# A change to a kernel

A Trainium2 kernel in raw Bass. Each change is traced through the code before it is run; then its result is given, and at the end why.

## The inputs

From the reference program:

~~~python
D_MODEL = 1024
BATCH = 1
SEQ = 256
DEPTH = 2
GRID_W = 64
CTX_LEN = 256
ATTN_HEADS = 4
ATTN_HEAD_DIM = 64
ATTN_V_DIM = 2 * ATTN_HEAD_DIM
ATTN_WIDTH = ATTN_HEADS * ATTN_V_DIM
CONV_WIDTH = D_MODEL // 4
CONV_K = 3
POOL_WIDTH = D_MODEL // 4
POOL_WINDOWS = (2, 4, 8, 16)
POOL_GROUPS = len(POOL_WINDOWS)
POOL_GROUP_DIM = POOL_WIDTH // POOL_GROUPS
MIX_WIDTH = ATTN_WIDTH + CONV_WIDTH + POOL_WIDTH
D_FF = 2816
ROPE_BASE = 10000.0
Q_BLOCK = 128
N_MOD = 9
EPS = 1e-6
COL_SIZES = (ATTN_WIDTH, ATTN_WIDTH, ATTN_WIDTH, CONV_WIDTH, CONV_WIDTH, CONV_WIDTH, POOL_WIDTH)
COL_SPLITS = tuple(int(v) for v in np.cumsum(COL_SIZES)[:-1])
IN_COLS = sum(COL_SIZES)
kernel_name = "hymba_diffattn_conv_pool_macaron_dit"
_drawn_inputs = setup_inputs
def setup_inputs(seed: int = 0) -> dict:
    key = jax.random.key(seed)
    ks = jax.random.split(key, 20)
    def n(k, shape, s):
        return jax.random.normal(k, shape, jnp.float32) * s
    return {
        "x": n(ks[0], (BATCH, SEQ, D_MODEL), 1.0),
        "c": n(ks[1], (BATCH, D_MODEL), 1.0),
        "ctx": n(ks[2], (BATCH, CTX_LEN, D_MODEL), 1.0),
        "c_ctx": n(ks[3], (D_MODEL,), 1.0),
        "norm_w": 1.0 + n(ks[4], (DEPTH, 3, D_MODEL), 0.1),
        "w_mod": n(ks[5], (DEPTH, D_MODEL, N_MOD * D_MODEL), 0.5 * D_MODEL ** -0.5),
        "b_mod": n(ks[6], (DEPTH, N_MOD * D_MODEL), 0.02),
        "ffn1_w_gu": n(ks[7], (DEPTH, D_MODEL, 2 * D_FF), D_MODEL ** -0.5),
        "ffn1_w_down": n(ks[8], (DEPTH, D_FF, D_MODEL), D_FF ** -0.5),
        "ffn2_w_gu": n(ks[9], (DEPTH, D_MODEL, 2 * D_FF), D_MODEL ** -0.5),
        "ffn2_w_down": n(ks[10], (DEPTH, D_FF, D_MODEL), D_FF ** -0.5),
        "w_in": n(ks[11], (DEPTH, D_MODEL, IN_COLS), D_MODEL ** -0.5),
        "w_out": n(ks[12], (DEPTH, MIX_WIDTH, D_MODEL), MIX_WIDTH ** -0.5),
        "q_norm_w": 1.0 + n(ks[13], (DEPTH, ATTN_HEAD_DIM), 0.1),
        "k_norm_w": 1.0 + n(ks[14], (DEPTH, ATTN_HEAD_DIM), 0.1),
        "lambda_qk": n(ks[15], (DEPTH, 4, ATTN_HEAD_DIM), 0.1),
        "subln_w": 1.0 + n(ks[16], (DEPTH, ATTN_V_DIM), 0.1),
        "conv_w": n(ks[17], (DEPTH, CONV_K, CONV_WIDTH), CONV_K ** -0.5),
        "pool_w": n(ks[18], (DEPTH, POOL_GROUPS, POOL_GROUP_DIM, POOL_GROUP_DIM), POOL_GROUP_DIM ** -0.5),
        "pool_scale": 1.0 + n(ks[19], (DEPTH, POOL_WIDTH), 0.1),
    }
def setup_inputs(seed=0):
    import zlib
    import numpy as np
    out = dict(_drawn_inputs(seed))
    spreads = {}
    factors = {'q_norm_w': 5.227, 'k_norm_w': 5.438, 'lambda_qk': 8.0, 'pool_scale': 3.214}
    for name, (base, spread) in spreads.items():
        noise = np.random.default_rng([zlib.crc32(name.encode()), seed]).standard_normal(out[name].shape)
        drawn = base * np.exp(spread * noise) if base else spread * noise
        out[name] = __import__('jax').numpy.asarray(drawn.astype(out[name].dtype))
    for name, factor in factors.items():
        out[name] = (out[name] * factor).astype(out[name].dtype)
    return out
~~~

## The kernel

This version passes the check below. Parts that the changes do not touch are left out, as marked.

~~~python
import math
from contextlib import ExitStack
import numpy as np
import concourse.bass as bass
from concourse import mybir
from concourse.alu_op_type import AluOpType as ALU
F32, F32R = mybir.dt.float32, mybir.dt.float32r
ACT = mybir.ActivationFunctionType
AX = mybir.AxisListType
P = 128
D = 1024
DC = D // P
S = 256
T = 2 * S
DEPTH = 2
F_FF = 2816
FC = F_FF // P
H = 4
DH = 64
N_MOD = 9
# ... lines 21 to 25 left out
TILES = 8
BLK = TILES * P
RING = 5
SPL = 4
GU = 2 * FC
DN = FC
HALF = DN // 2
QKB, CB, VB, OB = 8, 8, 4, 8
VQ = QKB
CQ = VQ + VB
OQ = CQ + CB
STEPS = 2 * CB
C_SLOTS = (6, 7, 0, 1, 2, 3, 4, 5)
TAIL_CHUNKS = (6, 7, 4, 5, 0, 1, 2, 3)
FFN = GU + DN
MIX = VB + QKB + CB + OB
PER_LAYER = 2 * FFN + MIX
NB = DEPTH * PER_LAYER
HN = D // 2
PAIRS = DC // 2
UNITS = DEPTH * N_MOD * 2
UC = HN // P * 2
START_UNITS = 4
# ... lines 49 to 54 left out
DN_BANKS = ((0, 1, 2, 3), (4, 6, 7, 5))
FIRST = 3
FIRST_BANKS = ((0, 1, 2), (0, 1, 2), (5, 6, 7), (0, 1, 2), (0, 1, 2), (0, 1, 2))
# ... lines 58 to 65 stand in the diff
                  ("eps", 1), ("sel", 8), ("ones", P),
                  ("qw", DEPTH), ("kw", DEPTH), ("subln", DEPTH), ("conv", DEPTH * 2 * 3),
                  ("pscale", DEPTH * 2),
                  ("cos", S), ("sin", S), ("rcnt", 2 * S), ("halves", P),
                  ("ident", P), ("poolw", DEPTH * 2 * P), ("pick", 64)):
    COLS[_name] = (_at, _n)
    _at += _n
NCOL = _at
EARLY = COLS["qw"][0]
NLAM = DEPTH * 4 * DH
def program(nc, wstream, wmod, cols, x_t, out):
    with ExitStack() as ctx:
        def sb(name, shape, dt=F32):
# ... lines 79 to 115 stand in the diff
        hidden.close()
        wm0_place = ExitStack()
        wm0 = wm0_place.enter_context(nc.sbuf_tensor("wm0", [P, PAIRS, START_UNITS, 2, HN], F32))
        wm0_rows = wm0_place.enter_context(nc.sbuf_tensor("wm0_rows", [P, HN], F32))
        lamk = wm0_place.enter_context(nc.sbuf_tensor("lamk", [P, NLAM], F32))
        lamt = wm0_place.enter_context(nc.sbuf_tensor("lamt", [P, 2, DH], F32))
        wm0_place.close()
        kq = sb("kq", [P, 8, T])
        vt = sb("vt", [P, 4, T])
        cx = sb("cx", [P, 8, T])
# ... lines 126 to 132 stand in the diff
        difT = sb("difT", [P, 2, 4, P])
        of = sb("of", [P, 4, H, P])
        pad0 = sb("pad0", [P, 2, PW])
# ... lines 136 to 145 stand in the diff
            assert i + n <= COLS[name][1]
            return K[:, a:a + n]
        cols_in = sem("cols_in")
        x_in = sem("x_in")
        raw_in = [sem(f"raw_in{i}") for i in range(RING)]
        hi_done = sem("hi_done")
        lo_done = sem("lo_done")
        block_done = sem("block_done")
# ... lines 154 to 165 left out
        mod_col = sem("mod_col")
        part_done = sem("part_done")
        h_done = sem("h_done")
        sq_done = sem("sq_done")
        ssq_done = sem("ssq_done")
        stat_done = sem("stat_done")
        ln_done = sem("ln_done")
        rstd_done = sem("rstd_done")
# ... lines 174 to 176 left out
        silu_done = sem("silu_done")
        mul_done = sem("mul_done")
        ah_done = sem("ah_done")
        al_done = sem("al_done")
# ... lines 181 to 208 left out
        pool_mm = sem("pool_mm")
        dve_step = sem("dve_step")
        lam_in = sem("lam_in")
# ... lines 212 to 223 stand in the diff
            return width(m) // S
        ADDED = DC - 1
        def staggered(m):
            return 0 < m < 5
        JOINT = DC // 2
# ... lines 229 to 232 left out
        PART0 = {0: 0, 1: 7, 2: 11, 3: 18, 5: 25}
        def h_count(m, d, s):
            late = (JOINT if m != 1 else 0) + JOINT * s
            return H0[m] + d + 1 + (late if m < 4 and d >= JOINT else 0)
# ... lines 237 to 240 left out
        def stat_count(m, s):
            return ST0[m] + 1 + (s if staggered(m) else 0)
# ... lines 243 to 270 left out
        def _(sp):
            sp.dma_start(K[:, 0:EARLY], cols[:, 0:EARLY]).then_inc(cols_in, 16)
# ... lines 273 to 280 left out
            for n in range(NB):
                if n >= RING:
                    sp.wait_ge(block_done, n - RING + 1)
                sp.dma_start(raw[:, n % RING, :], wstream[n]).then_inc(raw_in[n % RING], 16)
# ... lines 285 to 292 left out
        def _(pool):
            u0 = START_UNITS * PAIRS
            for c in range(2):
                pool.dma_start(wm[:, c, :, :].rearrange("p a n -> p (a n)"), wmod[u0 + c]).then_inc(wm_in[c], 16)
# ... lines 297 to 325 left out
        def _(act):
            def split(n):
                act.wait_ge(raw_in[n % RING], 16 * (n // RING + 1))
                if n >= SPL:
                    act.wait_ge(block_done, n - SPL + 1)
                act.activation(whi[:, n % SPL, :, :].rearrange("p a b -> p (a b)"), raw[:, n % RING, :], ACT.Copy)\
                    .then_inc(hi_done, 1)
            def split_next(n):
                if n + SPL < NB:
                    split(n + SPL)
            def silu(f, j, n0, w):
                act.wait_ge(block_done, n0 + 2 * j + 2)
                if FC * f + j >= 2:
                    act.wait_ge(mul_done, FC * f + j - 1)
                act.activation(sil[:, j % 2, 0:w], ps[:, gu_bank(f, 2 * j), 0:w], ACT.Silu).then_inc(silu_done, 1)
            def hidden_high(f, j, w):
                act.wait_ge(mul_done, FC * f + j + 1)
                act.activation(ah[:, j * T:j * T + w], af[:, j % 2, 0:w], ACT.Copy).then_inc(ah_done, 1)
            def ffn(l, st):
                f = 2 * l + (st == 2)
                n0 = PER_LAYER * l + (0 if st == 0 else FFN + MIX)
                m = 3 * l + st
                w = width(m)
                for j in range(FC):
                    split_next(n0 + 2 * j)
                    if j:
                        hidden_high(f, j - 1, w)
                    split_next(n0 + 2 * j + 1)
                    silu(f, j, n0, w)
# ... lines 355 to 392 stand in the diff
                a, b = (0, width(m)) if s is None else (s * S, s * S + S)
                q = s or 0
                if m > 0:
                    act.wait_ge(h_done, h_count(m - 1, d, q))
                elif d == 0:
                    act.wait_ge(x_in, 16)
                if d >= 2:
                    act.wait_ge(ssq_done, add_count(m, d - 2, q))
                elif m > 0:
                    act.wait_ge(stat_done, ST0[m])
                act.activation(sq[:, d % 2, a:b], h[:, d, a:b], ACT.Square).then_inc(sq_done, 1)
            def root(m, s):
                a, g = slice(s * S, (s + 1) * S), 2 * m + s + 1
                act.wait_ge(stat_done, stat_count(m, s))
                act.activation(lnv[:, a], ps[:, STAT_BANK[m], a], ACT.Ln, bias=col("eps"), scale=1.0 / D)\
                    .then_inc(ln_done, 1)
                act.wait_ge(ln_done, g)
                act.activation(rstd[:, a], lnv[:, a], ACT.Exp, scale=-0.5).then_inc(rstd_done, 1)
            def high(m, s, d):
                l, st = divmod(m, 3)
                g = xstep(m, d, s)
                act.wait_ge(xt_done, g)
                act.activation(xh[:, d, s * S:(s + 1) * S], xt[:, (g - 1) % 4, :], ACT.Identity,
                               bias=modc[:, N_MOD * l + 3 * st, d, s:s + 1]).then_inc(xh_done, 1)
            def boundary(m, n):
                for d in range(JOINT, DC):
                    square(m, d, 0)
                split(n)
                root(m, 0)
                for d in range(DC):
                    high(m, 0, d)
                    if d == 2:
                        split(n + 1)
                    if d == 5:
                        split(n + 2)
                for d in range(JOINT, DC):
                    square(m, d, 1)
                split(n + 3)
                root(m, 1)
                for d in range(DC):
                    high(m, 1, d)
            def mixer(l):
# ... lines 435 to 437 left out
                def lnexp(c):
# ... lines 439 to 442 left out
                    act.activation(lnk[:, 0:wid(c)], ps[:, stat_bank(c), 0:wid(c)], ACT.Ln, bias=col("eps"),
                                   scale=1.0 / DH).then_inc(lnk_done, 1)
# ... lines 445 to 449 left out
                for b in range(QKB):
                    split_next(n0 + b)
                    act.wait_ge(block_done, n0 + b + 1)
                    act.activation(kq[:, b, 0:wid(b)], ps[:, b % 4, 0:wid(b)], ACT.Copy).then_inc(evac, 1)
# ... lines 454 to 460 left out
                def unit_exp(k):
# ... lines 462 to 467 left out
                    for b in range(2):
                        for j in range(len(hds)):
                            keys = slice(j * wk, (j + 1) * wk)
                            ins = act.activation(prob[:, u % 2, b, keys], ps[:, 2 * (u % 2) + b, keys], ACT.Exp,
                                                 bias=nmax[:, u % 2, b, j:j + 1],
# ... lines 473 to 491 left out
                def tile_rstd(t, p):
# ... lines 493 to 505 left out
                    act.activation(rq[:, g % 2, :], lnk[:, :], ACT.Exp, scale=-0.5).then_inc(orstd, 1)
                def chunk_high(k):
                    c = TAIL_CHUNKS[k]
                    act.wait_ge(y_done, 4 * l + k + 1)
                    act.activation(xh[:, c, 0:w], cx[:, c, 0:w], ACT.Copy).then_inc(ch_done, 1)
                def tile_high(t):
                    act.wait_ge(os_done, TB[l] + t + 1)
                    act.activation(xh[:, 0:H, t * P:(t + 1) * P], of[:, t, :, :], ACT.Copy).then_inc(yh_done, 1)
# ... lines 514 to 519 left out
                act.wait_ge(block_done, n0 + CQ)
                for t in sorted(range(4), key=value_copied):
                    act.activation(vt[:, t, :], ps[:, 4 + t, :], ACT.Copy).then_inc(evac, 1)
# ... lines 523 to 543 left out
                split_next(n0 + OQ - 1)
                tile_high(0)
                tile_high(1)
                chunk_high(3)
# ... lines 548 to 570 stand in the diff
            for d in range(DC):
                square(0, d)
            split(0)
            split(1)
            root(0, 0)
            root(0, 1)
            for d in range(DC):
                high(0, 0, d)
                if d == 5:
                    split(2)
            for d in range(DC):
                high(0, 1, d)
            split(3)
            act.wait_ge(lam_red, 1)
            act.activation(lamc[:, :, 2:4], lamc[:, :, 0:2], ACT.Exp).then_inc(lam_exp, 1)
# ... lines 586 to 594 stand in the diff
            def own(ins):
                steps[0] += 1
                ins.then_inc(dve_step, 1)
                dve.wait_ge(dve_step, steps[0])
            def split(n):
                dve.wait_ge(hi_done, n + 1)
                dve.tensor_tensor(wlo[:, n % RING, :, :].rearrange("p a b -> p (a b)"), raw[:, n % RING, :],
                                  whi[:, n % SPL, :, :].rearrange("p a b -> p (a b)").bitcast(F32), ALU.subtract)\
                    .then_inc(lo_done, 1)
            def split_next(n):
                if n + SPL < NB:
                    split(n + SPL)
            def mod_pair(u, p):
# ... lines 608 to 611 left out
                for r in range(2):
                    c = 2 * p + r
                    for v in range(2):
                        sc = cs[:, 2 * c + v:2 * c + v + 1]
                        src, acc = wm[:, p % 2, r, :], macc[:, v, :]
# ... lines 617 to 624 left out
            def mod_rows_out(f):
                dve.wait_ge(mod_sum, SET_ENDS[f])
                dve.tensor_copy(mrows[:, :], ps[:, ROWS_BANK, 0:P]).then_inc(mod_rows, 1)
            def mod_columns(f):
# ... lines 629 to 631 left out
                bias = col("b_mod", u0 * UC, n * UC).rearrange("p (u j v) -> p u j v", u=n, v=2)
                flat = modc[:, :, :, :].rearrange("p a b c -> p (a b c)")[:, u0 * UC:(u0 + n) * UC]
                dve.tensor_tensor(flat.rearrange("p (u j v) -> p u j v", u=n, v=2), turned, bias, ALU.add)\
                    .then_inc(mod_col, n)
            def hidden(f, j, w):
                dve.wait_ge(silu_done, FC * f + j + 1)
                dve.tensor_tensor(af[:, j % 2, 0:w], sil[:, j % 2, 0:w], ps[:, gu_bank(f, 2 * j + 1), 0:w], ALU.mult)\
                    .then_inc(mul_done, 1)
            def hidden_low(f, j, w):
                dve.wait_ge(ah_done, FC * f + j + 1)
                dst = slice(j * T, j * T + w)
                dve.tensor_tensor(al[:, dst], af[:, j % 2, 0:w], ah[:, dst].bitcast(F32), ALU.subtract)\
                    .then_inc(al_done, 1)
            def gate_columns(m):
                l, st = divmod(m, 3)
                dve.wait_ge(mod_col, 2 * (N_MOD * l + 3 * st + 3))
                own(dve.tensor_scalar(gcol[:, m, :, :], modc[:, N_MOD * l + 3 * st + 2, :, :],
                                      1.0 if st == 1 else 0.5, None, ALU.mult))
            def update(m, d, bank, s=None):
                for v in range(streams(m + 1)) if s is None else (s,):
                    ins = dve.scalar_tensor_tensor(h[:, d, v * S:(v + 1) * S], ps[:, bank, v * S:(v + 1) * S],
                                                   gcol[:, m, d, v:v + 1], h[:, d, v * S:(v + 1) * S],
                                                   ALU.mult, ALU.add)
                ins.then_inc(h_done, 1)
            def add_square(m, d, s=None):
                a, b = (0, width(m)) if s is None else (s * S, s * S + S)
                q = s or 0
                dve.wait_ge(sq_done, sq_count(m, d, q))
                if d == 0:
                    if m > 0:
                        dve.wait_ge(stat_done, ST0[m])
                    dve.tensor_copy(ssq[:, a:b], sq[:, 0, a:b]).then_inc(ssq_done, 1)
                else:
                    dve.wait_ge(ssq_done, add_count(m, d, q) - 1)
                    dve.tensor_tensor(ssq[:, a:b], ssq[:, a:b], sq[:, d % 2, a:b], ALU.add).then_inc(ssq_done, 1)
            def scale_columns(m):
                l, st = divmod(m, 3)
                dve.wait_ge(mod_col, 2 * (N_MOD * l + 3 * st + 2))
                own(dve.scalar_tensor_tensor(
                    acol[:, m, :, :].rearrange("p a b -> p (a b)"),
                    modc[:, N_MOD * l + 3 * st + 1, :, :].rearrange("p a b -> p (a b)"), 1.0,
                    col("norm_w", m * DC * 2, DC * 2), ALU.add, ALU.mult))
# ... lines 674 to 690 left out
            def norm_stream(m, s):
                for d in range(DC):
                    scaled(m, s, d)
                    if d >= 2:
                        low(m, s, d - 2)
                low(m, s, DC - 2)
                low(m, s, DC - 1)
            def part(m, d, s, n):
                k = d - JOINT
                if m != 1:
                    dve.wait_ge(h_done, H0[m] + JOINT + k + 1)
                if s == 0 or (m != 1 and d < DC - 1):
                    dve.wait_ge(part_done, PART0[m] + JOINT * s + k + 1)
                elif m == 1:
                    dve.wait_ge(block_done, n - TAIL + k + 1)
                else:
                    dve.wait_ge(block_done, n)
            def boundary(m, n, banks):
                for d in range(JOINT, DC):
                    part(m - 1, d, 0, n)
                    update(m - 1, d, banks[0][d % 4], 0)
                    if d > JOINT:
                        add_square(m, d - 1, 0)
                split(n)
                for d in range(DC):
                    scaled(m, 0, d)
                    if d >= 2:
                        low(m, 0, d - 2)
                    if d == 3:
                        split(n + 1)
                    if d == 6:
                        split(n + 2)
                low(m, 0, DC - 2)
                low(m, 0, DC - 1)
                for d in range(JOINT, DC):
                    part(m - 1, d, 1, n)
                    update(m - 1, d, banks[1][d % 4], 1)
                    if d > JOINT:
                        add_square(m, d - 1, 1)
                split(n + 3)
                norm_stream(m, 1)
            def ffn(l, st):
# ... lines 733 to 751 left out
                hidden_low(f, FC - 1, w)
                nd = n0 + GU
                for b in range(HALF - 1):
                    split_next(nd + b)
                    mods(GU + b)
                    if nu and b == ROWS_AT[f]:
                        mod_rows_out(f)
# ... lines 759 to 819 stand in the diff
                cw = COLS["conv"][0] + (2 * l + c) * 3
                u, y = cu[:, c, 0:ns, :], sv(c)
                dve.wait_ge(evac, EV[l] + CQ + 5 + c)
                dve.wait_ge(pads_zero, 2 * l + 1)
                own(dve.tensor_tensor(u[:, :, 1:S + 1], sv(c), sv(2 + c), ALU.mult))
                own(dve.tensor_scalar(y, u[:, :, 1:S + 1], K[:, cw + 1:cw + 2], None, ALU.mult))
                own(dve.scalar_tensor_tensor(y, u[:, :, 0:S], K[:, cw:cw + 1], y, ALU.mult, ALU.add))
                own(dve.scalar_tensor_tensor(y, u[:, :, 2:S + 2], K[:, cw + 2:cw + 3], y, ALU.mult, ALU.add))
            def conv_gate(l, c):
                w = ntile(l)
                dve.wait_ge(evac, EV[l] + CQ + 7 + c)
                dve.tensor_tensor(cx[:, 4 + c, 0:w], cx[:, c, 0:w], cx[:, 4 + c, 0:w], ALU.mult).then_inc(y_done, 1)
# ... lines 832 to 837 left out
            def pool_window(l, c, k):
                ns = ntile(l) // S
                src, dst = (pad0, pad1) if k % 2 == 0 else (pad1, pad0)
# ... lines 841 to 849 left out
            def pool_end(l, c):
                ns = ntile(l) // S
                u = cx[:, 6 + c, 0:ns * S].rearrange("p (s t) -> p s t", t=S)
                dve.tensor_tensor(u, cy[:, 0:ns, :], u, ALU.subtract).then_inc(pooled_done, 1)
# ... lines 854 to 861 left out
            def rope(l, b):
# ... lines 863 to 865 left out
                dve.scalar_tensor_tensor(kq[:, b, 0:wb], kq[:, b, 0:wb], col("kw", l) if b < 4 else qws[:, l:l + 1],
                                         rq[:, b % 2, 0:wb], ALU.mult, ALU.mult).then_inc(qk_used, 1)
# ... lines 868 to 871 left out
                dve.tensor_tensor(kq[:, b, 0:S], kq[:, b, 0:S], rot[:, :], ALU.add).then_inc(qk_ready, 1)
# ... lines 873 to 886 left out
            def mixer(l):
# ... lines 888 to 930 left out
                def tile_scale(t):
# ... lines 932 to 934 left out
                    dve.scalar_tensor_tensor(flat(of[:, t, :, :]), flat(of[:, t, :, :]), lamc[:, l, 6:7],
                                             rq[:, g % 2, :], ALU.mult, ALU.mult).then_inc(os_done, 1)
# ... lines 937 to 983 left out
                split_next(n0 + OQ - 1)
                for t in range(NT[l]):
                    tile_low(t)
# ... lines 987 to 1015 stand in the diff
                add_square(0, d)
            split(0)
# ... lines 1018 to 1022 left out
            bias = col("b_mod", 0, START_UNITS * UC).rearrange("p (u j v) -> p u j v", u=START_UNITS, v=2)
            flat = modc[:, :, :, :].rearrange("p a b c -> p (a b c)")[:, 0:START_UNITS * UC]
            dve.tensor_tensor(flat.rearrange("p (u j v) -> p u j v", u=START_UNITS, v=2), turned, bias, ALU.add)\
                .then_inc(mod_col, START_UNITS)
            dve.wait_ge(mod_col, START_UNITS)
# ... lines 1028 to 1035 left out
            norm_stream(0, 1)
            split(3)
            dve.wait_ge(lam_in, 16)
            lambda_sums()
            dve.wait_ge(cols2_in, 16)
            lambda_ends()
# ... lines 1042 to 1050 stand in the diff
                pe.matmul(out_ap, hi_w, hi_x, start=start, stop=False)
                pe.matmul(out_ap, hi_w, lo_x, start=False, stop=False)
                return pe.matmul(out_ap, lo_w, hi_x, start=False, stop=stop)
            def column_block(n, bank, a, b, last=True, between=None):
                pe.wait_ge(lo_done, n + 1)
# ... lines 1056 to 1060 left out
                if last:
                    ins.then_inc(block_done, 1)
                return ins
            def first_blocks(m, n):
                for s in range(streams(m)):
                    a, b = s * S, (s + 1) * S
                    last = s == streams(m) - 1
                    for c in range(DC):
                        pe.wait_ge(xl_done, xstep(m, c, s))
                        for q in range(2):
                            if c == 0:
                                pe.wait_ge(lo_done, n + q + 1)
                            ins = three(ps[:, FIRST_BANKS[m][q], a:b], whi[:, (n + q) % SPL, c, :],
                                        wlo[:, (n + q) % RING, c, :], xh[:, c, a:b], xl[:, c, a:b],
                                        c == 0, c == DC - 1)
                            if last and c == DC - 1:
                                ins.then_inc(block_done, 1)
# ... lines 1078 to 1132 stand in the diff
                for c in range(DC):
                    if c % 2 == 0 or c == DC - 1:
                        pe.wait_ge(wm0_in[(c + 1) // 2], 16)
                    for u in range(START_UNITS):
                        ins = pe.matmul(ps[32 * u:32 * u + 2, 5, :], cs[:, 2 * c:2 * c + 2],
# ... lines 1138 to 1153 left out
            def mod_turn(f):
                pe.wait_ge(mod_rows, f + 1)
                pe.transpose(ps[:, TURN_BANK, 0:P], mrows[:, :], col("ident", 0, P)).then_inc(mod_turned, 1)
            def norm_stat(m, s=None):
                a, b = (0, width(m)) if s is None else (s * S, s * S + S)
                q = s or 0
                pe.wait_ge(ssq_done, add_count(m, ADDED - 1, q))
                pe.matmul(ps[:, STAT_BANK[m], a:b], col("ones", 0, P), ssq[:, a:b], start=True, stop=False)
                pe.wait_ge(sq_done, sq_count(m, DC - 1, q))
                pe.matmul(ps[:, STAT_BANK[m], a:b], col("ones", 0, P), sq[:, (DC - 1) % 2, a:b], start=False, stop=True)\
                    .then_inc(stat_done, 1)
            def ffn(l, st):
# ... lines 1166 to 1170 left out
                F0 = FC * f
                first_blocks(m, n0)
                for i in range(GU // 4):
                    for e in range(FIRST if i == 0 else 0, 4):
                        if e % 2 == 0 and i:
                            pe.wait_ge(mul_done, F0 + 2 * i + e // 2 - 1)
# ... lines 1177 to 1179 left out
                def down(hf, b, order, banks, a=0, z=w, first=0, final=HALF - 1, parts=0):
                    n = n0 + GU + HALF * hf + b
                    pe.wait_ge(lo_done, n + 1)
                    for r, d in order:
                        if hf == 0 and b == 0 and r == 0:
                            pe.wait_ge(mul_done, F0 + FC - (d < 2))
                        src = (2 * b + r) * T
                        ins = three(ps[:, banks[d], a:z], whi[:, n % SPL, 4 * r + d, :],
                                    wlo[:, n % RING, 4 * r + d, :], ah[:, src + a:src + z], al[:, src + a:src + z],
                                    b == first and r == 0, b == final and r == 1)
                        if r == 1 and d < parts:
                            ins.then_inc(part_done, 1)
                    return ins
                by_row = [(r, d) for r in range(2) for d in range(4)]
                by_bank = [(r, d) for d in range(4) for r in range(2)]
                pairs = [(r, d) for g in range(2) for r in range(2) for d in (2 * g, 2 * g + 1)]
                for b in range(HALF):
                    pe.wait_ge(al_done, F0 + 2 * b + 2)
                    down(0, b, pairs if b == 0 else by_row, DN_BANKS[0]).then_inc(block_done, 1)
                    if nu == GU // 4 and b in (1, 5):
                        mod_sums(f, u0 + nu - 2 + b // 4)
                    if f == 0 and b == 8:
                        mod_sums(f, LATE_UNIT)
                    if nu and b == ROWS_AT[f] + 1:
                        mod_turn(f)
# ... lines 1205 to 1210 stand in the diff
                pe.wait_ge(h_done, H0[m] + JOINT)
                for b in range(main, HALF - 1):
                    down(1, b, by_row, DN_BANKS[0], 0, S, first=main)
                down(1, HALF - 1, by_bank, DN_BANKS[0], 0, S, first=main, parts=4)
                pe.wait_ge(h_done, H0[m] + 2 * JOINT)
                for b in range(main, HALF - 1):
                    down(1, b, by_row, DN_BANKS[1], S, T, first=main).then_inc(block_done, 1)
                    if b == main:
                        norm_stat(m + 1, 0)
                down(1, HALF - 1, by_bank, DN_BANKS[1], S, T, first=main, parts=3).then_inc(block_done, 1)
            def mixer(l):
# ... lines 1222 to 1240 left out
                def value_block(b):
                    n = n0 + VQ + b
                    pe.wait_ge(lo_done, n + 1)
# ... lines 1244 to 1250 left out
                    ins.then_inc(block_done, 1)
                us = units(l)
                def scores(k):
# ... lines 1254 to 1259 left out
                    for j, hd in enumerate(hds):
                        for b in range(2):
                            rows = slice(DH * b, DH * b + DH)
# ... lines 1263 to 1303 left out
                def half_block(p):
                    j, half = divmod(p, 2)
                    n = n0 + CQ + j
                    if half == 0:
                        pe.wait_ge(lo_done, n + 1)
# ... lines 1309 to 1314 left out
                    order = TAIL_CHUNKS if j == CB - 1 else range(DC)
# ... lines 1316 to 1318 left out
                    if half == 1:
                        ins.then_inc(block_done, 1)
                    elif j == CB - 1:
                        ins.then_inc(x_free, 1)
                def out_part(d, chunks, a, b, start=False, stop=False, last=False):
                    n = n0 + OQ + d
                    pe.wait_ge(lo_done, n + 1)
# ... lines 1326 to 1328 left out
                    if last:
                        ins.then_inc(block_done, 1)
# ... lines 1331 to 1362 left out
                for d in range(FIRST):
                    out_part(d, TAIL_CHUNKS[3:4], 0, w)
                pe.wait_ge(yl_done, TB[l] + NT[l])
                for d in range(FIRST):
                    out_part(d, range(4), w - S, w, stop=True, last=True)
                column_block(n0 + OQ + 3, 3, 0, w)
                if l == 1:
# ... lines 1370 to 1375 stand in the diff
                        if s == 1:
                            pe.wait_ge(h_done, h_count(m, d - 4, 0))
                        half = column_block(n0 + OQ + d, OUT_BANKS[s][d % 4], s * S, (s + 1) * S, last=False)
                        half.then_inc(block_done if s else part_done, 1)
                        if s == 1 and d == JOINT:
                            norm_stat(m + 1, 0)
            pe.wait_ge(cols_in, 16)
            norm_stat(0)
            mod_start()
# ... lines 1385 to 1393 stand in the diff
    a = a.transpose(3, 0, 2, 1, 4)
    return a.reshape(-1, P, BLK)
def kernel(x, c, ctx, c_ctx, norm_w, w_mod, b_mod, ffn1_w_gu, ffn1_w_down, ffn2_w_gu, ffn2_w_down,
# ... lines 1397 to 1467 left out
~~~

## The check

Each version is built for the chip and then run in the instruction-level simulator with its race detector on. The run must end, and the outputs must be finite and agree with the reference within bounds. A version can fail by a data race, a semaphore race, a deadlock, NaN or inf, wrong values, a read of memory that it has not written, or a refusal by the build. The simulator fills memory that was never written with NaN and refuses most reads of bytes that still belong to an earlier tile.

## Change 1, to the kernel above

~~~diff
--- before.py
+++ after.py
@@ -58,8 +58,6 @@
 STAT_BANK = (4, 3, 4, 3, 3, 4)
 OUT_BANKS = ((4, 5, 6, 7), (0, 1, 2, 3))
 TAIL = 4
-XW = S + 2
-XROW = T + 16
 COLS = {}
 _at = 0
 for _name, _n in (("c", DC * 2), ("norm_w", DEPTH * 3 * DC * 2), ("b_mod", DEPTH * N_MOD * DC * 2),
@@ -79,37 +77,9 @@
             return ctx.enter_context(nc.sbuf_tensor(name, shape, dt))
         def sem(name):
             return ctx.enter_context(nc.semaphore(name))
-        ring = ExitStack()
-        raw = ring.enter_context(nc.sbuf_tensor("raw", [P, RING, BLK], F32))
-        ring.close()
-        wlo = sb("wlo", [P, RING, TILES, P], F32R)
-        whi = sb("whi", [P, SPL, TILES, P], F32R)
-        h = sb("h", [P, DC, T])
-        xh = sb("xh", [P, DC, XROW], F32R)
-        xl = sb("xl", [P, DC, XROW], F32R)
-        xh32 = xh[:, :, :].bitcast(F32)
-        wm = sb("wm", [P, 2, 2, HN])
-        K = sb("K", [P, NCOL])
-        cs = sb("cs", [P, DC * 2])
         modc = sb("modc", [P, DEPTH * N_MOD, DC, 2])
         acol = sb("acol", [P, DEPTH * 3, DC, 2])
         gcol = sb("gcol", [P, DEPTH * 3, DC, 2])
-        lamc = sb("lamc", [P, DEPTH, 8])
-        qws = sb("qws", [P, 16])
-        mrows = sb("mrows", [P, P])
-        srow = sb("srow", [P, 2, 2, 8])
-        shared_a = sb("shared_a", [P, 3 * T])
-        macc = shared_a[:, 0:2 * HN].rearrange("p (v n) -> p v n", v=2)
-        sq = shared_a[:, 0:2 * T].rearrange("p (a t) -> p a t", a=2)
-        ssq = shared_a[:, 2 * T:3 * T]
-        shared_b = sb("shared_b", [P, 4 * T])
-        sil = shared_b[:, 0:2 * T].rearrange("p (a t) -> p a t", a=2)
-        af = shared_b[:, 2 * T:4 * T].rearrange("p (a t) -> p a t", a=2)
-        lnv = shared_b[:, 0:T]
-        rstd = shared_b[:, T:2 * T]
-        xt = shared_b[:, 2 * T:4 * T].rearrange("p (a t) -> p a t", a=4)
-        rstd_last = shared_b[:, T + S:2 * T]
-        gu_last = af[:, :, S:T]
         hidden = ExitStack()
         ah = hidden.enter_context(nc.sbuf_tensor("ah", [P, FC * T], F32R))
         al = hidden.enter_context(nc.sbuf_tensor("al", [P, FC * T], F32R))
@@ -126,7 +96,6 @@
         sqk = sb("sqk", [P, 2, T])
         lnk = sb("lnk", [P, T])
         rq = sb("rq", [P, 2, T])
-        shf = sb("shf", [P, S])
         rot = sb("rot", [P, S])
         prob = sb("prob", [P, 2, 2, T])
         att = sb("att", [P, 3, T])
@@ -136,10 +105,37 @@
         pad1 = sb("pad1", [P, 2, PW])
         cu = sb("cu", [P, 2, 2, S + 2])
         cy = sb("cy", [P, 2, S])
+        fill = sb("fill", [P, 184])
+        ring = ExitStack()
+        raw = ring.enter_context(nc.sbuf_tensor("raw", [P, RING, BLK], F32))
+        ring.close()
+        wlo = sb("wlo", [P, RING, TILES, P], F32R)
+        whi = sb("whi", [P, SPL, TILES, P], F32R)
+        h = sb("h", [P, DC, T])
+        xh = sb("xh", [P, DC, T], F32R)
+        xl = sb("xl", [P, DC, T], F32R)
+        xh32 = xh[:, :, :].bitcast(F32)
+        wm = sb("wm", [P, 2, 2, HN])
+        K = sb("K", [P, NCOL])
+        cs = sb("cs", [P, DC * 2])
+        lamc = sb("lamc", [P, DEPTH, 8])
+        qws = sb("qws", [P, 16])
+        mrows = sb("mrows", [P, P])
+        shared_a = sb("shared_a", [P, 3 * T])
+        macc = shared_a[:, 0:2 * HN].rearrange("p (v n) -> p v n", v=2)
+        sq = shared_a[:, 0:2 * T].rearrange("p (a t) -> p a t", a=2)
+        ssq = shared_a[:, 2 * T:3 * T]
+        shared_b = sb("shared_b", [P, 4 * T])
+        sil = shared_b[:, 0:2 * T].rearrange("p (a t) -> p a t", a=2)
+        af = shared_b[:, 2 * T:4 * T].rearrange("p (a t) -> p a t", a=2)
+        lnv = shared_b[:, 0:T]
+        rstd = shared_b[:, T:2 * T]
+        xt = shared_b[:, 2 * T:4 * T].rearrange("p (a t) -> p a t", a=4)
         nmax = sb("nmax", [P, 2, 2, 2])
         lsum = sb("lsum", [P, 2, 2, 2])
         linv = sb("linv", [P, 2, 2, 2])
         nlin = sb("nlin", [P, 2, 2])
+        shf = sb("shf", [P, S])
         ps = ctx.enter_context(nc.psum_tensor("ps", [P, 8, T], F32))
         def col(name, i=0, n=1):
             a = COLS[name][0] + i
@@ -212,12 +208,6 @@
         lam_red = sem("lam_red")
         lam_exp = sem("lam_exp")
         out_sem = sem("out_sem")
-        shift_hi = sem("shift_hi")
-        shift_lo = sem("shift_lo")
-        ha_hi = sem("ha_hi")
-        ha_lo = sem("ha_lo")
-        gu_scaled = sem("gu_scaled")
-        srow_done = sem("srow_done")
         def width(m):
             return T if m < 5 else S
         def streams(m):
@@ -355,38 +345,18 @@
                 hidden_high(f, FC - 1, w)
                 for b in range(HALF):
                     split_next(n0 + GU + b)
-                for d in range(JOINT):
-                    square(m + 1, d)
-                ln_exp_tables()
+                if m + 1 < 6:
+                    for d in range(JOINT):
+                        square(m + 1, d)
+                    ln_exp_tables()
                 nd = n0 + GU + HALF
                 for b in range(HALF - TAIL):
                     split_next(nd + b)
-                boundary(m + 1, nd + HALF)
-            def high_last(d):
-                act.wait_ge(h_done, h_count(4, d, 0))
-                act.activation(xh[:, d, S:T], h[:, d, 0:S], ACT.Identity, scale=acol[:, 5, d, 0:1]).then_inc(ha_hi, 1)
-            def ffn_last():
-                f, w = 3, S
-                F0 = FC * f
-                n0 = PER_LAYER + FFN + MIX
-                for j in range(FC):
-                    split_next(n0 + 2 * j)
-                    if j:
-                        hidden_high(f, j - 1, w)
-                    b = 2 * j % 4
-                    act.wait_ge(block_done, n0 + 2 * j + 2)
-                    if j >= 2:
-                        act.wait_ge(mul_done, F0 + j - 1)
-                    act.activation(srow[:, j % 2, :, 0:1], ps[:, b:b + 2, S:S + 1], ACT.Copy).then_inc(srow_done, 1)
-                    split_next(n0 + 2 * j + 1)
-                    act.wait_ge(gu_scaled, j + 1)
-                    act.wait_ge(srow_done, j + 1)
-                    act.wait_ge(mul_done, F0 + j - 1)
-                    act.activation(sil[:, j % 2, 0:w], gu_last[:, 0, :], ACT.Silu, bias=srow[:, j % 2, 0, 0:1])\
-                        .then_inc(silu_done, 1)
-                hidden_high(f, FC - 1, w)
-                for b in range(DN - TAIL):
-                    split_next(n0 + GU + b)
+                if m + 1 < 6:
+                    boundary(m + 1, nd + HALF)
+                else:
+                    for b in range(HALF - TAIL, HALF):
+                        split_next(nd + b)
             def ln_exp_tables():
                 act.preload_act_table_set("natural_log_exp_and_others")
             def square(m, d, s=None):
@@ -548,23 +518,18 @@
                 for t in range(2, NT[l]):
                     tile_high(t)
                 m = 3 * l + 2
+                for d in range(JOINT):
+                    split_next(n0 + OQ + d)
+                    square(m, d)
                 if l == 0:
-                    for d in range(JOINT):
+                    boundary(m, n0 + OQ + OB)
+                else:
+                    for d in range(JOINT, DC):
                         split_next(n0 + OQ + d)
                         square(m, d)
-                    boundary(m, n0 + OQ + OB)
-                else:
-                    act.wait_ge(mod_col, UNITS)
-                    act.activation(xh[:, :, T:T + 2], modc[:, N_MOD + 6, :, :], ACT.Copy).then_inc(shift_hi, 1)
+                    root(m, 0)
                     for d in range(DC):
-                        split_next(n0 + OQ + d)
-                        high_last(d)
-                        square(m, d)
-                    act.wait_ge(stat_done, stat_count(m, 0))
-                    act.activation(lnv[:, 0:S], ps[:, STAT_BANK[m], 0:S], ACT.Ln, bias=col("eps"), scale=1.0 / D)\
-                        .then_inc(ln_done, 1)
-                    act.wait_ge(ln_done, 2 * m + 1)
-                    act.activation(rstd_last, lnv[:, 0:S], ACT.Exp, scale=-0.5).then_inc(rstd_done, 1)
+                        high(m, 0, d)
             act.wait_ge(cols_in, 16)
             act.activation(cs[:, :], col("c", 0, DC * 2), ACT.Silu).then_inc(cs_done, 1)
             ln_exp_tables()
@@ -586,9 +551,7 @@
             for l in range(DEPTH):
                 ffn(l, 0)
                 mixer(l)
-                if l == 0:
-                    ffn(l, 2)
-            ffn_last()
+                ffn(l, 2)
         @block.vector
         def _(dve):
             steps = [0]
@@ -759,61 +722,31 @@
                 if nu:
                     mod_columns(f)
                 gate_columns(m)
-                scale_columns(m + 1)
+                if m + 1 < 6:
+                    scale_columns(m + 1)
                 split_next(nd + HALF - 1)
                 dve.wait_ge(block_done, nd + HALF)
                 for d in range(JOINT):
                     update(m, d, DN_BANKS[0][d])
-                    if d:
+                    if m + 1 < 6 and d:
                         add_square(m + 1, d - 1)
-                add_square(m + 1, JOINT - 1)
+                if m + 1 < 6:
+                    add_square(m + 1, JOINT - 1)
                 nd += HALF
                 for b in range(HALF - TAIL):
                     split_next(nd + b)
-                dve.wait_ge(block_done, nd + HALF - TAIL)
-                for d in range(JOINT, DC):
-                    update(m, d, DN_BANKS[1][d % 4])
-                boundary(m + 1, nd + HALF, DN_BANKS)
-            def low_last(d):
-                dve.wait_ge(ha_hi, d + 1)
-                dve.scalar_tensor_tensor(xl[:, d, S:T], h[:, d, 0:S], acol[:, 5, d, 0:1],
-                                         xh[:, d, S:T].bitcast(F32), ALU.mult, ALU.subtract).then_inc(ha_lo, 1)
-            def ffn_last():
-                f, m, w = 3, 5, S
-                F0 = FC * f
-                n0 = PER_LAYER + FFN + MIX
-                rows = rstd_last.rearrange("p (o t) -> p o t", o=1).broadcast_to([P, 2, S])
-                gate_columns(m)
-                for j in range(FC):
-                    split_next(n0 + 2 * j)
-                    if j:
-                        hidden_low(f, j - 1, w)
-                    b = 2 * j % 4
-                    if j == 0:
-                        dve.wait_ge(rstd_done, 2 * m + 1)
-                    dve.wait_ge(srow_done, j + 1)
-                    dve.tensor_tensor(gu_last, ps[:, b:b + 2, 0:S], rows, ALU.mult).then_inc(gu_scaled, 1)
-                    split_next(n0 + 2 * j + 1)
-                    dve.wait_ge(gu_scaled, j + 1)
-                    dve.wait_ge(silu_done, F0 + j + 1)
-                    dve.scalar_tensor_tensor(af[:, j % 2, 0:w], gu_last[:, 1, :], srow[:, j % 2, 1, 0:1],
-                                             sil[:, j % 2, 0:w], ALU.add, ALU.mult).then_inc(mul_done, 1)
-                hidden_low(f, FC - 1, w)
-                nd = n0 + GU
-                for b in range(HALF):
-                    split_next(nd + b)
-                dve.wait_ge(block_done, nd + HALF)
-                for d in range(JOINT):
-                    update(m, d, DN_BANKS[1][d])
-                nd += HALF
-                for b in range(HALF - TAIL):
-                    split_next(nd + b)
-                for d in range(JOINT, DC):
-                    if d < DC - 1:
-                        dve.wait_ge(part_done, PART0[m] + d - JOINT + 1)
-                    else:
-                        dve.wait_ge(block_done, nd + HALF)
-                    update(m, d, DN_BANKS[0][d % 4])
+                if m + 1 < 6:
+                    dve.wait_ge(block_done, nd + HALF - TAIL)
+                    for d in range(JOINT, DC):
+                        update(m, d, DN_BANKS[1][d % 4])
+                    boundary(m + 1, nd + HALF, DN_BANKS)
+                else:
+                    for d in range(JOINT, DC):
+                        if d < DC - 1:
+                            dve.wait_ge(part_done, PART0[m] + d - JOINT + 1)
+                        else:
+                            dve.wait_ge(block_done, nd + HALF)
+                        update(m, d, DN_BANKS[1][d % 4])
             def conv_sum(l, c):
                 ns = ntile(l) // S
                 sv = lambda j: cx[:, j, 0:ns * S].rearrange("p (s t) -> p s t", t=S)
@@ -987,29 +920,23 @@
                 m = 3 * l + 1
                 gate_columns(m)
                 scale_columns(m + 1)
+                for d in range(JOINT):
+                    split_next(n0 + OQ + d)
+                    dve.wait_ge(block_done, n0 + OQ + d + 1)
+                    update(m, d, d)
+                    if d:
+                        add_square(m + 1, d - 1)
+                add_square(m + 1, JOINT - 1)
                 if l == 0:
-                    for d in range(JOINT):
+                    boundary(m + 1, n0 + OQ + OB, OUT_BANKS)
+                else:
+                    for d in range(JOINT, DC):
                         split_next(n0 + OQ + d)
                         dve.wait_ge(block_done, n0 + OQ + d + 1)
-                        update(m, d, d)
-                        if d:
+                        update(m, d, d % 4)
+                        if d > JOINT:
                             add_square(m + 1, d - 1)
-                    add_square(m + 1, JOINT - 1)
-                    boundary(m + 1, n0 + OQ + OB, OUT_BANKS)
-                    return
-                dve.wait_ge(shift_hi, 1)
-                dve.tensor_tensor(xl[:, :, T:T + 2], modc[:, N_MOD + 6, :, :], xh[:, :, T:T + 2].bitcast(F32),
-                                  ALU.subtract).then_inc(shift_lo, 1)
-                for d in range(DC):
-                    dve.wait_ge(block_done, n0 + OQ + d + 1)
-                    update(m, d, d % 4)
-                    if d:
-                        low_last(d - 1)
-                        add_square(m + 1, d - 1)
-                    if d < DC - 1:
-                        split_next(n0 + OQ + d)
-                low_last(DC - 1)
-                split_next(n0 + OQ + DC - 1)
+                    norm_stream(m + 1, 0)
             dve.wait_ge(cols_in, 16)
             dve.memset(ps[:, 5, :], 0.0).then_inc(rows_zero, 1)
             for d in range(ADDED):
@@ -1042,9 +969,7 @@
             for l in range(DEPTH):
                 ffn(l, 0)
                 mixer(l)
-                if l == 0:
-                    ffn(l, 2)
-            ffn_last()
+                ffn(l, 2)
         @block.tensor
         def _(pe):
             def three(out_ap, hi_w, lo_w, hi_x, lo_x, start, stop):
@@ -1078,55 +1003,6 @@
                     if staggered(m) and s == 0:
                         norm_stat(m, 1)
                     column_block(n + 2, FIRST_BANKS[m][2], a, b, last)
-            def chunk_last(n, bank, c):
-                return three(ps[:, bank, 0:XW], whi[:, n % SPL, c, :], wlo[:, n % RING, c, :],
-                             xh[:, c, S:S + XW], xl[:, c, S:S + XW], c == 0, c == DC - 1)
-            def ffn_last():
-                f, m, w = 3, 5, S
-                n0 = PER_LAYER + FFN + MIX
-                pe.wait_ge(shift_lo, 1)
-                for q in range(FIRST):
-                    pe.wait_ge(lo_done, n0 + q + 1)
-                for c in range(DC):
-                    if c == DC - 1:
-                        norm_stat(m)
-                    pe.wait_ge(ha_lo, c + 1)
-                    if c == 0:
-                        pe.wait_ge(h_done, h_count(4, JOINT + FIRST - 1, 0))
-                    for q in range(FIRST):
-                        ins = chunk_last(n0 + q, q, c)
-                        if c == DC - 1:
-                            ins.then_inc(block_done, 1)
-                pe.wait_ge(h_done, h_count(4, DC - 1, 0))
-                for b in range(FIRST, GU):
-                    if b % 2 == 0:
-                        pe.wait_ge(gu_scaled, b // 2 - 1)
-                    pe.wait_ge(lo_done, n0 + b + 1)
-                    for c in range(DC):
-                        ins = chunk_last(n0 + b, b % 4, c)
-                    ins.then_inc(block_done, 1)
-                def down(hf, b, order, parts=0):
-                    n = n0 + GU + HALF * hf + b
-                    banks = DN_BANKS[1 - hf]
-                    pe.wait_ge(lo_done, n + 1)
-                    for r, d in order:
-                        src = (2 * b + r) * T
-                        ins = three(ps[:, banks[d], 0:w], whi[:, n % SPL, 4 * r + d, :],
-                                    wlo[:, n % RING, 4 * r + d, :], ah[:, src:src + w], al[:, src:src + w],
-                                    b == 0 and r == 0, b == HALF - 1 and r == 1)
-                        if r == 1 and d < parts:
-                            ins.then_inc(part_done, 1)
-                    ins.then_inc(block_done, 1)
-                by_row = [(r, d) for r in range(2) for d in range(4)]
-                by_bank = [(r, d) for d in range(4) for r in range(2)]
-                pe.wait_ge(rstd_done, 2 * m + 1)
-                for b in range(HALF):
-                    pe.wait_ge(al_done, FC * f + 2 * b + 2)
-                    down(0, b, by_row)
-                pe.wait_ge(gu_scaled, FC)
-                for b in range(HALF - 1):
-                    down(1, b, by_row)
-                down(1, HALF - 1, by_bank, parts=3)
             def mod_start():
                 pe.wait_ge(cs_done, 1)
                 pe.wait_ge(rows_zero, 1)
@@ -1205,6 +1081,11 @@
                 if nu:
                     pe.wait_ge(mod_col, SET_ENDS[f])
                     pe.wait_ge(mod_rows, f + 1)
+                if not staggered(m + 1):
+                    for b in range(HALF - 1):
+                        down(1, b, by_row, DN_BANKS[1]).then_inc(block_done, 1)
+                    down(1, HALF - 1, by_bank, DN_BANKS[1], parts=3).then_inc(block_done, 1)
+                    return
                 main = HALF - TAIL
                 for b in range(main):
                     down(1, b, by_row, DN_BANKS[1], final=main - 1).then_inc(block_done, 1)
@@ -1370,6 +1251,7 @@
                     for d in range(JOINT, OB):
                         pe.wait_ge(h_done, h_count(m, d - 4, 0))
                         column_block(n0 + OQ + d, d % 4, 0, w)
+                    norm_stat(m + 1)
                     return
                 for s in range(2):
                     for d in range(JOINT, OB):
@@ -1385,9 +1267,7 @@
             for l in range(DEPTH):
                 ffn(l, 0)
                 mixer(l)
-                if l == 0:
-                    ffn(l, 2)
-            ffn_last()
+                ffn(l, 2)
 def blocks_of(w, rows_per_block, col_chunks):
     k, n = w.shape
     a = w.reshape(k // (rows_per_block * P), rows_per_block, P, n // (col_chunks * P), col_chunks * P)
~~~

### Trace

1. Hunks in order.
- Constants: `XW` and `XROW` go.
- Allocation: `modc`, `acol`, `gcol` and the `hidden` overlay come first. `fill` is added. `raw`/`wlo`, `whi`, `h`, `xh`, `xl`, `K` and the rest move behind the overlay. `shf` leaves the overlay, `srow`, `rstd_last` and `gu_last` go, and `xh`/`xl` rows shrink to `T`.
- Semaphores: the six used by `ffn_last` go.
- ACT: `ffn` gains `m + 1 < 6` guards, `high_last` and `ffn_last` go, and the layer-1 mixer ends with squares, `root`, `high`.
- DVE: same guards, the layer-1 tail becomes updates, `add_square`, `norm_stream(m + 1, 0)`, and the last updates read `DN_BANKS[1]`.
- PE: `ffn_last` goes, `ffn` gets a non-staggered second half, and the mixer gains `norm_stat(m + 1)`.

2. Overlay. `hidden.close()` frees `ah` and `al`, 22*512*4 = 45056 bytes each, 90112 together. Whatever follows the mixer buffers must not start below that, or `raw` lands on `al` while weights stream. Bytes: `kq` 16384, `vt` 8192, `cx` 16384, `sqk` 4096, `lnk` 2048, `rq` 4096, `rot` 1024, `prob` 8192, `att` 6144, `difT` 4096, `of` 8192, `cu` 4128, `cy` 2048, `fill` 736: sum 85760. The pads take 16*PW bytes. The line defining `PW` is left out; with 16 extra columns (PW = 272) they take 4352, and the total is exactly 90112. That `fill` is 184 words fits this precisely. `wm0`, `wm0_rows`, `lamk` and `lamt` make 70144, which is inside.

3. Space against the version before. Its overlay stack was 85760 - 736 + 1024 + 4352 = 90400. Now it is 288 bytes smaller, `shf` adds 1024 outside, `xh` and `xl` lose 2*8*16*4 = 1024, and `srow` loses 128. The total shrinks by 416 bytes. `raw` and `wlo` are still both 20480 bytes at one address, as the in-place split uses them.

4. Removed names. Printed uses of `srow`, `gu_last`, `rstd_last`, `XROW`, `shift_*`, `ha_*` and `gu_scaled` all lie in removed lines. `shf` is still defined before use. No dangling name is visible.

5. Layer-1 mixer tail: can the three engines lock? PE runs `column_block(n0 + OQ + d, d % 4, 0, w)` for d = 4..7 after `h_done` for update d-4. DVE iteration d: `split_next(n0 + OQ + d)` needs the ACT split of block OQ+d+4, which waits for block OQ+d done. Block d itself was split four iterations earlier. ACT's split at d stands after `square(m, d - 1)`, which needs update d-1 and add d-3.
- d = 0: split, update 0, no add.
- d = 3: update 3, add 2; then add 3 after the loop.
- d = 4: update 4, no add.
- d = 7: update 7, add 6.
Adds 0..6 are seven, equal to `ADDED`. Square 7 needs add 5, made in DVE iteration 6. No cycle appears.

6. `norm_stat(5)` after PE's block 7: it waits for add 6 and square 7, both reachable as above, and writes bank 4, columns 0:256. The out blocks use banks 0 to 3. ACT `root(5, 0)` waits for `stat_count(5, 0)`; `staggered(5)` is false, so that is `ST0[5] + 1`, the same single increment that the removed `norm_stat(m)` gave. `ln_done` goal is g = 2*5+0+1 = 11: five norms of two streams make ten, plus this one.

7. Does `high(5, 0, d)` overwrite `xh[:, d, 0:S]` while out-projection matmuls still read it? The removed code used columns S:T there. The chain now: `high` waits for `xt_done`, produced by `scaled` after `rstd`, after `stat_done`. `norm_stat` needs square 7, hence update 7, hence `block_done` of the last out block. The Trainium skill, on TensorE, states that matmuls start and complete in program order, so all earlier blocks have finished too. The `xl` writes come after the same chain. The waits inside `scaled` and `low` are left out.

8. `first_blocks(5, n0)`: `streams(5)` = 1, so `last` is true at s = 0. Blocks n0 and n0+1 go to banks 0 and 1, n0+2 to bank 2. Each waits on `xl_done`, behind all updates reading banks 0..3. Weights n0..n0+3 were split by the mixer's `split_next` up to OQ+7, so `lo_done` is met. The first ACT `split_next(n0)` waits for `block_done` n0+1, which the first blocks give.

9. `shared_b`: `silu` j = 0 writes over `lnv`, j = 1 over `rstd`, and `af` over `xt`. `silu` waits for `block_done` n0+2, which needs chunk 7 of `xl_done`, that is the end of the norm's reads. Middle trip j = 11: `mul_done` 66+10 = 76 guards the same slot. j = 21 is alike.

10. Hidden product and overlay. The first `ah` write waits for `mul_done`, after `xl_done` of the norm, so mixer buffers under it are dead on the printed DVE, ACT and PE paths. Does f = 3 find its modulation schedule? `nu` is set in left-out lines; the printed guards `if nu and ...` and `if nu:` skip the work when it is zero. `gate_columns(5)` waits for 2*(9+6+3) = 36 = `UNITS`.

11. PE second half. `staggered(6)` is false for m = 5 only; m = 0, 2, 3 give m+1 = 1, 3, 4 and keep the old path. Blocks 0..9 and then 10 write `DN_BANKS[1]` = 4, 6, 7, 5 with start at b = 0, r = 0 and stop at b = 10, r = 1. Groups are in separate banks, so the bank-wide clear of `has_written` that the Trainium skill describes on its PSUM page hits no neighbour. Bank 4 was last read by `Ln`, already upstream of `xl_done`. `parts=3` gives `part_done` 26, 27, 28.

12. DVE finish. d = 4, 5, 6 wait for 26, 27, 28 from `PART0[5]` = 25, and d = 7 waits for `block_done` `nd + HALF` = NB. Banks read: 4, 6, 7, 5, each closed before its increment while PE is in another bank. The first half updates d = 0..3 from banks 0..3 after `block_done`, while PE writes the other four. Eight `h_done` increments result, as in the removed tail. ACT's extra `split_next` beyond block NB-5 does nothing, since `n + SPL < NB` fails, and DVE splits through NB-1 as well.

13. Values: `high` adds `modc[:, 15, d, 0]`, the scale is `acol` 5 built by `scale_columns(5)`, and update uses `gcol` 5 with 0.5. This is the ordinary FFN arithmetic of the other three calls. `ln_exp_tables` is skipped only where no norm follows.

14. Weighing: no printed line yields a fault. The riskiest new access is `high` writing `xh[:, d, 0:S]` over the out-projection operands, closed by `norm_stat(m + 1)` standing behind the out blocks. The residual doubt lies in the left-out `PW`, `nu` and `xstep`. The forecast is a pass.

Verdict before the run: it passes the check (chance of passing: 89 in 100).

### Result

The version passed the check. It also gave the right result on a Trainium2 chip.

## Why change 1 passed

A near version failed with a data race:

~~~text
RaceCondition: Single-core race (core 0)
WRITE(al) without proper synchronization with prior op READ(wlo) which is PE instruction #1265, but this WRITE is only synchronized with PE instructions through #1238.
Prior Instruction I-8103 :  PE Matmult out=[dt.float32@ps_set:[[4096, 128], [1, 512]]] in=[dt.float32r@ah_set+1024:[[11264, 128], [1, 512]], dt.float32r@wlo_set:[[5120, 128], [1, 128]]] start_tensor_calc=False stop_tensor_calc=False tile_size=(128, 128) tile_position=(0, 0) 
[cut]
~~~

From that version to this one:

~~~diff
--- before.py
+++ after.py
@@ -106,4 +106,5 @@
         cu = sb("cu", [P, 2, 2, S + 2])
         cy = sb("cy", [P, 2, S])
+        fill = sb("fill", [P, 184])
         ring = ExitStack()
         raw = ring.enter_context(nc.sbuf_tensor("raw", [P, RING, BLK], F32))
~~~

The fragile place is the boundary between the overlay and the weight ring. `hidden.close()` releases `ah` and `al` (45056 bytes each, 90112 together). The mixer buffers reuse that space, and `raw` and `wlo` now follow them directly. The printed mixer buffers without `fill` and the pads make 85024 bytes. The pads take 16*PW; with PW = 272, inferred because its line is left out, they take 4352. That leaves 89376, short by 736 bytes. `fill = sb("fill", [P, 184])` is exactly 736 bytes.

In the near version, which differs only in lacking that line, the first 184 words of `wlo` slot 0 would coincide with the last 184 words of `al`: columns 328 to 511 of chunk 21. The message names both tensors. Its PE operands are `ah_set+1024`, chunk 2, and `wlo` without an offset, slot 0 tile 0. Layer 0's first `down(0, 1, ...)` fits: block 45, and 45 % 5 = 0. That matmul needs only `al_done` 4, so `hidden_low` for the last chunk is likely the unordered write.

The deciding rule comes from the code and the message: storage live at the same time must be disjoint; here it was not, and no semaphore orders this `al` write against that `wlo` read.

The trace in hindsight. The forecast was right. Step 2 decided it: it compared the overlay with the 90112 bytes of `ah` and `al`, named `raw` landing on `al` as the danger, and found that `fill` closes it. Recounted, 85760 plus 4352 gives 90112. PW = 272 was an inference there; the near version's race and this pass fit it without printing the value. No step that the forecast rests on is false. Step 1 is loose where it calls the six semaphores those used by `ffn_last`: `shift_hi` and `ha_hi` stand only in the removed layer-1 mixer tail and its helpers.

Steps 6 and 7 rested partly on left-out `ST0`, `xstep`, `scaled` and `low`; step 10 rested on the unseen `nu`. The pass on the simulator and the chip settles those doubts for this version.

To carry over. When live buffers are moved directly behind an overlay, add up every alternative layout in bytes and check that the layout which fixes the next address is at least as long as the longest one; a tensor that nothing reads may be what supplies the difference.
